# A change to a kernel

A Trainium2 kernel in raw Bass. Each change is traced through the code before it is run; then its result is given, and at the end why.

## The inputs

From the reference program:

~~~python
D_MODEL = 1024
BATCH = 1
SEQ = 1024
DEPTH = 1
GLA_HEADS = 4
GLA_DK = 64
GLA_DV = 128
GLA_KEY_W = GLA_HEADS * GLA_DK
GLA_VAL_W = GLA_HEADS * GLA_DV
GLA_GATE_RANK = 16
GLA_GATE_NORMALIZER = 16.0
GLA_CHUNK = 64
POOL_GROUPS = 4
POOL_WINDOWS = (2, 4, 8, 16)
POOL_W = D_MODEL // 2
POOL_GW = POOL_W // POOL_GROUPS
IN_WIDTHS = (GLA_KEY_W, GLA_KEY_W, GLA_VAL_W, GLA_VAL_W, GLA_GATE_RANK, POOL_W, D_MODEL, D_MODEL)
D_IN = sum(IN_WIDTHS)
N_GROUPS = 4
EXPERTS_PER_GROUP = 8
N_EXPERTS = N_GROUPS * EXPERTS_PER_GROUP
TOP_K_IN_GROUP = 2
D_EXPERT = 256
MOE_BLOCK = 128
NORM_EPS = 1e-6
MIX_WIDTH = D_MODEL
CONV_WIDTH = MIX_WIDTH // 2
ATTN_HEADS = 8
HEAD_DIM = (MIX_WIDTH - CONV_WIDTH) // ATTN_HEADS
ATTN_WIDTH = ATTN_HEADS * HEAD_DIM
CONV_K = 3
DILATED_CONFIGS = ((128, 1), (512, 4), (2048, 16))
Q_BLOCK = 128
NUM_BUCKETS = 32
MAX_DISTANCE = 1024
EPS = 1e-6
NEG = -1e30
_drawn_inputs = setup_inputs
def setup_inputs(seed=0):
    out = dict(first_inputs(seed))
    for name, value in second_inputs(seed + 1).items():
        if name != "x":
            out[name + "_2"] = value
    return out
def setup_inputs(seed=0):
    import zlib
    import numpy as np
    out = dict(_drawn_inputs(seed))
    spreads = {}
    factors = {'b_router_group': 7.763,
     'b_router_expert': 3.416,
     'conv_b_2': 8.0,
     'q_norm_w_2': 8.0,
     'k_norm_w_2': 8.0,
     'rel_bias_2': 3.091}
    for name, (base, spread) in spreads.items():
        noise = np.random.default_rng([zlib.crc32(name.encode()), seed]).standard_normal(out[name].shape)
        drawn = base * np.exp(spread * noise) if base else spread * noise
        out[name] = __import__('jax').numpy.asarray(drawn.astype(out[name].dtype))
    for name, factor in factors.items():
        out[name] = (out[name] * factor).astype(out[name].dtype)
    return out
~~~

## The kernel

This version passes the check below. Parts that the changes do not touch are left out, as marked.

~~~python
import numpy as np
import concourse.bass as bass
from concourse import mybir
F32 = mybir.dt.float32
F32R = mybir.dt.float32r
BF16 = mybir.dt.bfloat16
I32 = mybir.dt.int32
U32 = mybir.dt.uint32
ALU = mybir.AluOpType
ACTF = mybir.ActivationFunctionType
AX_X = mybir.AxisListType.X
P = 128
T = 1024
D = 1024
NT = T // P
KC = D // P
EPS = 1e-6
NEG = -1e30
NE = 32
# ... lines 20 to 23 left out
KB = 1024
NU = 64
TERMS = ((0, 0), (0, 1), (1, 0))
def constants():
# ... lines 28 to 30 left out
    same = (p[:, None] // 64) == (p[None, :] // 64)
# ... lines 32 to 43 left out
    order = ["ident", "cumtri", "blk", "upper", "ones", "inv", "iota", "base", "tok"]
    at, n = {}, 0
    for k in order:
        at[k] = (n, c[k].shape[1])
# ... lines 48 to 75 left out
class Count:
    def __init__(self, nc, name, step):
        self.sem = nc.alloc_semaphore(name)
# ... lines 79 to 82 left out
        self.name, self.pieces, self.sem, self.after = name, pieces, f"w{slot}", after
        self.landed = (self.sem, (name, len(pieces) - 1))
# ... lines 85 to 87 left out
class Kernel:
# ... lines 89 to 104 left out
    def sb(self, name, shape, dt, off):
        return self.nc.alloc_sbuf_tensor_at(name, shape, dt, offset=self.base + off)
# ... lines 107 to 111 left out
    def hit(self, name, key=None, step=1):
        if name not in self.count:
            self.count[name] = Count(self.nc, name, step)
        c = self.count[name]
        c.n += step
        if self.dry:
            c.value[key] = c.n
        assert key is None or c.value[key] == c.n, (name, key)
        return c.sem, step
    def dma(self, name, key=None):
        return self.hit(name, key, 16)
    def at(self, name, key=None):
        if self.dry:
            return None, 0
        return self.count[name].sem, self.count[name].value[key]
# ... lines 127 to 132 left out
    def bank(self, key, n=0):
        if key not in self.banks:
            while self.nbank % 8 + n > 8 or any(self.nbank % 8 + j in self.kept for j in range(n)):
                self.nbank += 1
            self.put(key, self.nbank % 8, n)
            self.nbank += n
        return self.banks[key]
    def put(self, key, b, n):
        if key not in self.banks:
# ... lines 142 to 145 left out
    def emptied(self, key):
        if self.dry:
            return []
        return [self.at(*self.empties[x]) if x in self.empties else
                self.at("act_emptied" if x in self.count["act_emptied"].value else "dve_emptied", x) for x in self.had[key]]
    def add_tile(self, name, pieces, slot, raw, hi, lo, after=None):
        self.tile[name] = Tile(self, name, pieces, slot, raw, hi, lo, after)
# ... lines 153 to 160 left out
    sb = k.sb
# ... lines 162 to 171 left out
    k.stat = sb("stat", [P, 96], F32, o + 6304)
# ... lines 173 to 181 left out
    k.x1d = k.dram("x1d", [T, D])
# ... lines 183 to 186 left out
def block_one(k):
    sb, a = k.sb, k.a
# ... lines 189 to 236 left out
    after = [("full", ends[19])] + [("full", ends[20])] * 3
# ... lines 238 to 295 left out
    k.bf = rt("bf", [1, 32])
    assert o <= 67 * KB
# ... lines 298 to 307 stand in the diff
    return w.rearrange("(p k) n -> p k n", p=P)
def experts(k):
    sb, a = k.sb, k.a
    order = [("g", 0), ("u", 0), ("g", 1), ("u", 1)]
    for e in range(NE):
        if e + 2 < NE:
            order += [("g", e + 2), ("u", e + 2)]
        order.append(("d", e))
    k.worder = order
    k.wat = {x: i for i, x in enumerate(order)}
# ... lines 318 to 331 stand in the diff
    for e in range(NE + 1):
        mine = []
        for _ in range(3):
            if n < len(order) and n - 5 <= (k.wat["g", e + 1] if e + 1 < NE else len(order)):
                mine.append(n)
                n += 1
        k.splits.append(mine)
# ... lines 339 to 350 stand in the diff
            pieces.append([(0, 8, 0, 128, w2[:, o1 + c * P:o1 + (c + 1) * P].rearrange("(k p) n -> p k n", p=P)),
                           (0, 8, 128, 256, w2[:, o2 + c * P:o2 + (c + 1) * P].rearrange("(k p) n -> p k n", p=P))])
# ... lines 353 to 356 left out
    ends += [("qk", 2 * j + 1) for j in range(4)] + [("vz", c, 7) for c in range(4)]
    k.b_ends = ends
    raw, hi, lo = part_bufs(k, "wB", [193 * KB, 169 * KB], [143 * KB, 159 * KB, 175 * KB], [151 * KB, 185 * KB, 183 * KB, 167 * KB])
    for i, p in enumerate(pieces):
        r = 1 if i % 2 and 3 <= i < 12 else 0
        place = {0: (2, 2), 1: (1, 3), 12: (0, 0), 13: (1, 3)}.get(i, (i % 2, i % 2))
# ... lines 363 to 377 stand in the diff
    k.H2 = (k.khi, k.klo)
# ... lines 379 to 391 left out
    k.vs = [sb(f"vs{i}", [P, 256], F32, o) for i, o in enumerate((203 * KB, 204 * KB, 12032, 13056))]
# ... lines 393 to 414 left out
def load_tile(k, sp, name):
    t = k.tile[name]
    for j, (k0, k1, c0, c1, src) in enumerate(t.pieces):
        sp.dma_start(t.raw[:, k0:k1, c0:c1], src).then_inc(*k.dma(t.sem, (name, j)))
def round_tile(k, act, name):
    t = k.tile[name]
    act.wait_ge(*(k.at("w_scaled", name) if name[0] == "B" else k.at(*t.landed)))
    if t.after:
        act.wait_ge(*k.at(*t.after))
    act.activation(t.hi[:, 0:t.kk, 0:t.cc], t.raw[:, 0:t.kk, 0:t.cc], ACTF.Copy).then_inc(*k.hit("w_hi", name))
def scale_tile(k, dve, name):
    t = k.tile[name]
    dve.wait_ge(*k.at(*t.landed))
    dve.tensor_tensor(t.raw[:], t.raw[:], fa(k.vecs[:, 24:25], [(1, 8), (0, 256)]), ALU.mult).then_inc(*k.hit("w_scaled", name))
def rest_tile(k, dve, name):
    t = k.tile[name]
    dve.wait_ge(*k.at("w_hi", name))
    dve.tensor_tensor(t.lo[:, 0:t.kk, 0:t.cc], t.raw[:, 0:t.kk, 0:t.cc], t.hi[:, 0:t.kk, 0:t.cc],
                      ALU.subtract).then_inc(*k.hit("w_lo", name))
def product_channels(k, pe, key, name, c0, X, nk, k0=0, parts=((0, 512), (512, 512))):
# ... lines 435 to 441 left out
def product_tokens(k, pe, key, name, lhs, order=tuple(range(KC))):
    t, bk = k.tile[name], k.bank(key, 1)
    for c in order:
        for j, (x, w) in enumerate(TERMS):
            ins = pe.matmul(k.ps[:, bk, 0:256], lhs(x, c), (t.hi, t.lo)[w][:, c, :],
                            start=(c == order[0] and j == 0), stop=(c == order[-1] and j == 2))
    return ins
# ... lines 449 to 470 left out
        pe.wait_ge(*k.at("w_lo", ("A", tile)))
# ... lines 472 to 477 left out
        pe.wait_ge(*k.at("w_lo", ("A", tile)))
# ... lines 479 to 541 left out
    key = ("inc", c4)
# ... lines 543 to 556 left out
        key = ("r", c, i)
# ... lines 558 to 581 left out
    key = ("pm", g)
# ... lines 583 to 590 left out
    key = ("st", i)
# ... lines 592 to 600 left out
    key = ("o", i)
# ... lines 602 to 619 left out
    key = ("ot", i)
# ... lines 621 to 646 left out
def tensor_out(k, pe):
    def out_proj(i, tt):
        key = ("op", i, tt)
        pe.wait_ge(*k.at("w_lo", ("O", tt)))
# ... lines 651 to 656 left out
        product_tokens(k, pe, key, ("O", tt), lhs).then_inc(*k.hit("full", key))
# ... lines 658 to 669 left out
    def rows(i):
        pe.wait_ge(*k.at("rows_vector", ("row_onehot", i)))
# ... lines 672 to 677 left out
    for i in range(NT + 1):
# ... lines 679 to 698 left out
        if i > 0:
# ... lines 700 to 703 left out
            ins.then_inc(*k.hit("logits", i - 1))
# ... lines 705 to 707 left out
    pe.wait_ge(*k.at("rows_vector", "counted"))
# ... lines 709 to 715 left out
def tensor_up(k, pe, q, s, parts):
    for c in range(KC):
        for j, (x, w) in enumerate(TERMS):
# ... lines 719 to 724 stand in the diff
    v = k.sgm[q][:].rearrange("p (f j) -> p j f", j=2)
    for j in range(2):
        ins = pe.transpose(k.ps[:, 4, j * P:(j + 1) * P], v[:, j, :], k.ident)
    return ins
def tensor_down(k, pe, q, parts):
    wv = [x[:].rearrange("p (j h q) n -> p j h (q n)", j=2, h=2) for x in parts]
    for half in range(2):
        for f in range(2):
            for j, (x, w) in enumerate(TERMS):
# ... lines 734 to 736 left out
def tensor_experts(k, pe):
    def turn(e):
        pe.wait_ge(*k.at(f"xg{e % 3}_in", e))
        if e > 1:
            pe.wait_ge(*k.at("xT_lo", e - 1))
        tensor_turn_rows(k, pe, e % 3, turned_bank(e)).then_inc(*k.hit("xg_turned", e))
    def up(e):
        q = e % 2
        pe.wait_ge(*k.at("xT_lo", e))
        if e >= 2:
            pe.wait_ge(*k.at("gated", e - 2))
        for s, kind in enumerate("gu"):
            t = k.tile[kind, e]
            pe.wait_ge(*k.at("w_lo", t.name))
            tensor_up(k, pe, q, s, (t.hi, t.lo)).then_inc(*k.hit("e_used", t.name))
# ... lines 752 to 758 left out
    def down(e):
# ... lines 760 to 764 left out
        pe.wait_ge(*k.at("w_lo", t.name))
        tensor_down(k, pe, e % 2, (t.hi, t.lo)).then_inc(*k.hit("e_used", t.name))
    pe.wait_ge(*k.at("dve_emptied", ("rows",)))
    pe.wait_ge(*k.at("rows_vector", "overflow_known"))
# ... lines 769 to 778 left out
    up(NE - 1)
    down(NE - 2)
# ... lines 781 to 788 stand in the diff
    ins.then_inc(*k.hit("o_tensor", "o_rows"))
    pe.wait_ge(*k.at("o_tables", "o_rows_known"))
# ... lines 791 to 806 left out
def tensor_last_norm(k, pe):
    def turn(i):
        key = ("hs", i)
        bk = k.bank(key, 2)
        for t in k.emptied(key):
            pe.wait_ge(*t)
        pe.wait_ge(*k.at("scaled", ("hs_scaled", i)))
# ... lines 814 to 832 stand in the diff
        for m in range(2):
            key = ("c", 2 * n + m)
            for t in k.bank(key, 2) * 0 or k.emptied(key):
                pe.wait_ge(*t)
            product_channels(k, pe, key, ("B", n), m * P, k.H2, KC).then_inc(*k.hit("full", key))
    for j in range(9):
        if j < 8:
            name, key = ("B", 8 + j // 2), ("qk", j)
            k.put(key, 2 * (j % 3), 2)
            for t in k.emptied(key):
                pe.wait_ge(*t)
            pe.wait_ge(*k.at("w_lo", name))
            product_channels(k, pe, key, name, (j % 2) * P, k.H2, KC).then_inc(*k.hit("full", key))
        if j > 0:
            key = ("ms", j - 1)
            bs = k.put(key, 6, 2)
            for t in k.emptied(key):
# ... lines 850 to 855 left out
    for c in range(2, 4):
        name = ("B", 12 + c)
        pe.wait_ge(*k.at("w_lo", name))
        for i in range(NT):
# ... lines 860 to 862 left out
            product_tokens(k, pe, key, name, lambda x, d: k.H2[x][:, d, i * P:(i + 1) * P]).then_inc(*k.hit("full", key))
# ... lines 864 to 1005 left out
def scalar_pre_decay(k, act, hf):
# ... lines 1007 to 1009 left out
    act.activation(flat(k.eb[:]), bps, ACTF.Exp, scale=1.0 / 16).then_inc(*k.hit("gate_scalar", ("decay", hf)))
    act.wait_ge(*k.at("gate_vector", ("end_gap", hf)))
    act.activation(k.e_[:], k.e_[:], ACTF.Exp, scale=1.0 / 16).then_inc(*k.hit("gate_scalar", ("end_decay", hf)))
    act.activation(k.a_[:], bps, ACTF.Exp, scale=-1.0 / 16).then_inc(*k.hit("act_emptied", ("b", hf)))
# ... lines 1014 to 1017 left out
def scalar_gla(k, act):
    def rows(c, i):
        key = ("r", c, i)
# ... lines 1021 to 1027 left out
    for i in range(NT):
# ... lines 1029 to 1035 left out
        for h in range(4):
            act.activation(k.osc[i % 2][:, h * P:(h + 1) * P], k.ps[:, ob + h % 2, (h // 2) * P:(h // 2 + 1) * P], ACTF.Square,
                           accum_out=k.stat[:, 16 + 4 * i + h:17 + 4 * i + h]).then_inc(*k.hit("squared", ("o_squared", (i, h))))
        act.wait_ge(*k.at("inverted", ("o_inverse", i)))
        s = k.stat[:, 16 + 4 * i:20 + 4 * i]
        act.activation(s, s, ACTF.Sqrt).then_inc(*k.hit("rooted", ("o_root", i)))
# ... lines 1042 to 1044 left out
    for g in range(4):
        if g == 2:
            scalar_split_o(k, act, NT - 1)
        key = ("pm", g)
        act.wait_ge(*k.at("full", key))
        bk = k.bank(key)
        act.activation(k.mhi[:, g, :], flat(k.ps[:, bk:bk + 2, :]), ACTF.Copy, scale=k.vecs[:, g:g + 1]).then_inc(*k.hit("hi_made", ("m_hi", g)))
# ... lines 1052 to 1055 left out
def scalar_branches(k, act):
    act.wait_ge(*k.at("dve_emptied", ("pm", 3)))
    for tt in range(4):
        if tt < 3:
            round_tile(k, act, ("A", 18 + tt))
        else:
            round_tile(k, act, ("O", 0))
# ... lines 1063 to 1065 left out
            act.activation(k.ghi[:, m, :], k.sg[0][m % 2][:], ACTF.Copy).then_inc(*k.hit("hi_made", ("merged_hi", m)))
def scalar_out(k, act):
# ... lines 1068 to 1073 stand in the diff
            if n >= 2:
                act.wait_ge(*k.at("logits", n - 2))
# ... lines 1076 to 1078 left out
        if i < NT:
            act.wait_ge(*k.at("dve_emptied", ("op", i, 3)))
            if i >= 2:
                act.wait_ge(*k.at("full", ("h2", i - 2)))
                act.wait_ge(*k.at(f"h2d{i % 2}_out", i - 2))
            act.wait_ge(*k.at("w_lo", ("O", 3)))
# ... lines 1085 to 1090 stand in the diff
        act.wait_ge(*k.at("xg_turned", e))
        if e >= 2:
            act.wait_ge(*k.at("e_used", ("u", e - 2)))
        bk = turned_bank(e)
        act.activation(k.xT[q][0][:], k.ps[:, bk:bk + 2, :].rearrange("p b (k t) -> p (b k) t", t=P), ACTF.Copy).then_inc(*k.hit("xT_hi", e))
    def gate(e):
        q = e % 2
        act.wait_ge(*k.at("e_used", ("u", e)))
# ... lines 1099 to 1101 left out
    def act_turned(e):
        q = e % 2
        act.wait_ge(*k.at("act_turned", e))
        if e >= 2:
# ... lines 1106 to 1126 stand in the diff
        for j, n in enumerate(k.splits[e]):
            if j == len(k.splits[e]) - 1 and e + 2 < NE:
                turned(e + 2)
            round_tile(k, act, k.worder[n])
        if e == NE - 2:
# ... lines 1132 to 1134 left out
            round_tile(k, act, ("B", 12))
            down(e)
        elif e == NE - 1:
            act_turned(e)
            round_tile(k, act, ("B", 13))
# ... lines 1140 to 1144 left out
            if e >= 1:
                down(e - 1)
# ... lines 1147 to 1154 stand in the diff
    act.wait_ge(*k.at("o_tensor", ("o_turned", j)))
    act.activation(k.xT[0][0][:], k.ps[:, 0:2, :].rearrange("p b (k t) -> p (b k) t", t=P), ACTF.Copy).then_inc(*k.hit("o_scalar", ("o_xT_hi", j)))
# ... lines 1157 to 1159 left out
    act.activation(k.aT[0][0][:], k.ps[:, 4, 0:256].rearrange("p (j t) -> p j t", j=2), ACTF.Copy).then_inc(*k.hit("o_scalar", ("o_aT_hi", j)))
    act.wait_ge(*k.at("o_tensor", ("o_down", j)))
# ... lines 1162 to 1184 stand in the diff
        act.wait_ge(*k.at("full", ("hs", i)))
        bk = k.bank(("hs", i))
        act.activation(k.khi[:, :, i * P:(i + 1) * P], k.ps[:, bk:bk + 2, :].rearrange("p b (k t) -> p (b k) t", t=P),
                       ACTF.Copy).then_inc(*k.hit("hi_made", ("hs_hi", i)))
# ... lines 1189 to 1203 stand in the diff
    values(NT - 1)
def take_tokens(k, act, c, i, n):
    key = ("vz", c, i)
    if n >= 4:
        act.wait_ge(*k.at(f"vz{n % 4}_out", n - 4))
# ... lines 1209 to 1212 left out
def scalar_project2(k, act):
# ... lines 1214 to 1219 left out
    for c in range(4):
        round_tile(k, act, ("B", 2 * c + 1))
# ... lines 1222 to 1224 left out
        round_tile(k, act, ("B", 2 * c + 2))
# ... lines 1226 to 1233 left out
    for j in range(9):
        if j < 8:
            if j % 2 == 0:
                round_tile(k, act, ("B", 9 + j // 2 if j < 6 else 14))
# ... lines 1238 to 1240 left out
            act.activation(k.sq[:], src, ACTF.Square).then_inc(*k.hit("qk_squared", j))
        if j > 0:
# ... lines 1243 to 1246 left out
            act.activation(k.rs[:], src, ACTF.Sqrt, bias=k.vecs[:, 23:24]).then_inc(*k.hit("act_emptied", ("ms", n)))
# ... lines 1248 to 1250 left out
            round_tile(k, act, ("B", 15))
        for i in range(NT):
            take_tokens(k, act, c, i, 8 * c + i)
def scalar_attention(k, act):
    act.wait_ge(*k.at("full", ("vz", 3, 7)))
    t = k.tile["C", 0]
    for u in range(NU + 6):
# ... lines 1258 to 1268 left out
        if 48 <= u < 56:
            if u == 48:
                act.wait_ge(*k.at(t.sem, (t.name, 0)))
# ... lines 1272 to 1402 left out
    key = ("inc", c4)
# ... lines 1404 to 1438 left out
        key = ("pm", g)
# ... lines 1440 to 1455 left out
def vector_gla_out(k, dve, i):
    dve.wait_ge(*k.at("squared", ("o_squared", (i, 3))))
# ... lines 1458 to 1487 left out
def vector_out(k, dve):
    def take(i, tt):
        key = ("op", i, tt)
# ... lines 1491 to 1495 left out
    for i in range(1, 4):
        rest_tile(k, dve, ("O", i))
# ... lines 1498 to 1503 left out
    for i in range(NT + 1):
        if i < NT:
            take(i, 1)
# ... lines 1507 to 1512 stand in the diff
            rstd(k, dve, k.stat[:, 48 + i:49 + i], 1.0 / D, ("h2_inverse", i))
# ... lines 1514 to 1516 left out
            dve.scalar_tensor_tensor(k.h2[i % 2][:], k.x1[:, i, :], k.stat[:, 48 + i:49 + i], k.g2b[:], ALU.mult,
# ... lines 1518 to 1521 left out
def vector_route(k, dve, i):
# ... lines 1523 to 1527 left out
    dve.wait_ge(*k.at("logits", i))
# ... lines 1529 to 1551 left out
def vector_rank(k, dve, i):
# ... lines 1553 to 1562 left out
    dve.tensor_scalar(k.rowhot[:, i % 2, 1, :], k.cs("iota"), k.rank[:, i, 1:2], None, ALU.is_equal).then_inc(*k.hit("rows_vector", ("row_onehot", i)))
def vector_rows(k, dve):
# ... lines 1565 to 1573 left out
    dve.tensor_copy(k.row3[:, 0:3], k.rtok[:, 0:3]).then_inc(*k.hit("rows_vector", "first_rows"))
    dve.tensor_tensor(k.rowi[:, 0:NE], k.rtok[:], k.none_i[:], ALU.add).then_inc(*k.hit("rows_vector", "gather_rows"))
# ... lines 1576 to 1581 left out
    dve.tensor_copy(k.ovi[:, 16:17], k.bf[:, 0:1]).then_inc(*k.hit("rows_vector", "count_known"))
    dve.tensor_copy(k.total[:], tot).then_inc(*k.hit("rows_vector", "overflow_known"))
# ... lines 1584 to 1633 left out
def vector_experts(k, dve):
# ... lines 1635 to 1637 left out
    def turned(e):
        q = e % 2
        dve.wait_ge(*k.at("xT_hi", e))
        bk = turned_bank(e)
        dve.tensor_tensor(k.xT[q][1][:], k.ps[:, bk:bk + 2, :].rearrange("p b (k t) -> p (b k) t", t=P), k.xT[q][0][:],
                          ALU.subtract).then_inc(*k.hit("xT_lo", e))
# ... lines 1644 to 1647 left out
    def act_turned(e):
        q = e % 2
        dve.wait_ge(*k.at("aT_hi", e))
# ... lines 1651 to 1667 stand in the diff
        for j, n in enumerate(k.splits[e]):
            if j == len(k.splits[e]) - 1 and e + 2 < NE:
                turned(e + 2)
            rest_tile(k, dve, k.worder[n])
# ... lines 1672 to 1674 left out
            scale_tile(k, dve, ("B", 12))
            scale_tile(k, dve, ("B", 13))
            gate(e + 1)
            down(e)
        elif e == NE - 1:
            act_turned(e)
            rest_tile(k, dve, ("B", 12))
# ... lines 1682 to 1696 left out
    rest_tile(k, dve, ("B", 13))
    scale_tile(k, dve, ("B", 0))
# ... lines 1699 to 1706 stand in the diff
        dve.tensor_tensor(k.olo_w[s][:], k.oraw[s % 2][:], k.ohi_w[s][:], ALU.subtract).then_inc(*k.hit("o_vector", ("o_w_lo", (j, s))))
# ... lines 1708 to 1716 left out
    dve.tensor_copy(k.ya[0][:, 512:1024], k.ps[:, 6, :]).then_inc(*k.hit("o_vector", ("o_ya_second", j)))
    dve.wait_ge(*k.at("o_ya_out", j))
def vector_last_norm(k, dve):
# ... lines 1720 to 1722 left out
    def first(i):
        q = i % 2
        dve.wait_ge(*k.at(f"x{i}", "sum"))
        dve.wait_ge(*k.at(f"yg0{q}_in", i))
        dve.scalar_tensor_tensor(k.xr[i][:], k.yg[0][q][:], k.wgt[:, i, 0:1], k.xr[i][:], ALU.mult,
                                 ALU.add).then_inc(*k.hit("combined", (i, 0)))
    def second(i):
# ... lines 1730 to 1732 left out
        if i >= 2:
            dve.wait_ge(*k.at("squared", ("x2_squared", i - 2)))
            dve.wait_ge(*k.at("x2_gained", i - 2))
        dve.scalar_tensor_tensor(k.ug[q][:], k.yg[1][q][:], k.wgt[:, i, 1:2], k.xr[i][:], ALU.mult,
                                 ALU.add).then_inc(*k.hit("combined", (i, 1)))
        dve.wait_ge(*k.at("combined", (i, 1)))
        if i == 0:
            dve.wait_ge(*k.at("gfb_in"))
        dve.tensor_tensor(k.xr[i][:], k.ug[q][:], k.gfb[:], ALU.mult).then_inc(*k.hit("x2_gained", i))
    def norms(i):
        s1, s2, both = k.stat[:, 64 + 2 * i:65 + 2 * i], k.stat[:, 65 + 2 * i:66 + 2 * i], k.stat[:, 64 + 2 * i:66 + 2 * i]
        dve.wait_ge(*k.at("squared", ("ug_squared", i)))
        dve.wait_ge(*k.at("squared", ("x2_squared", i)))
# ... lines 1746 to 1748 left out
    def turned(i):
        bk = k.bank(("hs", i))
        dve.wait_ge(*k.at("hi_made", ("hs_hi", i)))
        dve.tensor_tensor(k.klo[:, :, i * P:(i + 1) * P], k.ps[:, bk:bk + 2, :].rearrange("p b (k t) -> p (b k) t", t=P),
                          k.khi[:, :, i * P:(i + 1) * P], ALU.subtract).then_inc(*k.hit("dve_emptied", ("hs", i)))
    first(0)
    second(0)
    first(1)
# ... lines 1757 to 1767 stand in the diff
def vector_project2(k, dve):
    def V(ins):
# ... lines 1770 to 1782 left out
    for c in range(4):
        rest_tile(k, dve, ("B", 2 * c + 1))
        scale_tile(k, dve, ("B", 2 * c + 2))
# ... lines 1786 to 1793 left out
        rest_tile(k, dve, ("B", 2 * c + 2))
        if c > 0:
            scale_tile(k, dve, ("B", 2 * c + 3))
# ... lines 1797 to 1805 left out
            scale_tile(k, dve, ("B", 3))
# ... lines 1807 to 1813 left out
            rest_tile(k, dve, ("B", 9 + j // 2 if j < 6 else 14))
            if j < 6:
                scale_tile(k, dve, ("B", 10 + j // 2 if j < 4 else 14))
# ... lines 1817 to 1833 left out
    scale_tile(k, dve, ("B", 15))
    rest_tile(k, dve, ("B", 15))
def vector_attention(k, dve):
# ... lines 1837 to 1845 left out
    for u in range(NU + 6):
# ... lines 1847 to 1880 left out
        if 49 <= u <= 56:
# ... lines 1882 to 1884 left out
            if c == 7:
                ins.then_inc(*k.hit("w_lo", t.name))
# ... lines 1887 to 1895 left out
def vector_final(k, dve):
    dve.wait_ge(*k.at("attended", NU - 1))
    for tt in range(4):
        if tt < 3:
            rest_tile(k, dve, ("C", tt + 1))
        for i in range(NT):
# ... lines 1902 to 1907 left out
            dve.scalar_tensor_tensor(k.ost[q][:], k.x3[tt % 2][:, i, :], k.stat[:, 64 + 2 * i:65 + 2 * i], k.ps[:, k.bank(key), 0:256],
                                     ALU.mult, ALU.add).then_inc(*k.hit("dve_emptied", key))
def gpsimd_first(k, pool):
    pool.wait_ge(*k.at("dve_emptied", ("bias",)))
    pool.dma_start(k.gad, k.ex[:]).then_inc(*k.dma("gad_out"))
    pool.wait_ge(*k.at("full", ("u", 3)))
    for j in range(16):
        pool.wait_ge(*k.at("act_emptied", ("gate", j)))
        pool.dma_start(k.sgd[j * P:(j + 1) * P, :], k.stage[j % 2][:]).then_inc(*k.dma(f"sg{j % 2}_out", j))
    for i in range(NT):
        pool.wait_ge(*k.at("scaled", ("h2_scaled", i)))
        pool.dma_start(k.h2d[i * P:(i + 1) * P, :], k.h2[i % 2][:]).then_inc(*k.dma(f"h2d{i % 2}_out", i))
def gpsimd_gather(k, pool, s, rows):
    return pool.indirect_dma_start(k.xg[s][:], None, k.h2d, bass.IndirectOffsetOnAxis(rows, 0), bounds_check=T - 1, oob_is_err=False)
def gpsimd_scatter(k, pool, q, block):
    return pool.indirect_dma_start(k.y2d, bass.IndirectOffsetOnAxis(k.rowy[:, block:block + 1], 0), k.ya[q][:], None,
                                   bounds_check=2 * T - 1, oob_is_err=False)
def gpsimd_experts(k, pool):
    def gather(e):
        pool.wait_ge(*k.at("xg_turned", e - 3))
        gpsimd_gather(k, pool, e % 3, k.rowi[:, e:e + 1]).then_inc(*k.dma(f"xg{e % 3}_in", e))
    def scatter(e):
# ... lines 1930 to 1937 stand in the diff
    for e in range(3):
        gpsimd_gather(k, pool, e, k.row3[:, e:e + 1]).then_inc(*k.dma(f"xg{e}_in", e))
    pool.wait_ge(*k.at("rows_vector", "gather_rows"))
    pool.wait_ge(*k.at("dve_emptied", ("rows",)))
    pool.wait_ge(*k.at("rows_vector", "overflow_known"))
    gather(3)
    gather(4)
    for e in range(NE + 1):
        if e + 5 < NE:
# ... lines 1947 to 1954 stand in the diff
    gpsimd_gather(k, pool, 0, k.rowi[:, NE + j:NE + j + 1]).then_inc(*k.dma("o_xg_in", j))
    pool.wait_ge(*k.at("o_scalar", ("o_ya_first", j)))
    pool.wait_ge(*k.at("o_vector", ("o_ya_second", j)))
    gpsimd_scatter(k, pool, 0, NE + j).then_inc(*k.dma("o_ya_out", j))
    pool.wait_ge(*k.at("o_ya_out", j))
def store_tokens(k, pool, c, i, n):
    pool.wait_ge(*k.at("act_emptied", ("vz", c, i)))
    dst = (k.vd if c < 2 else k.zd)[i * P:(i + 1) * P, (c % 2) * 256:(c % 2) * 256 + 256]
    pool.dma_start(dst, k.vs[n % 4][:]).then_inc(*k.dma(f"vz{n % 4}_out", n))
def gpsimd_second(k, pool):
# ... lines 1965 to 1967 left out
    for c in range(4):
        pool.wait_ge(*k.at("hi_made", ("yc_hi", c)))
        pool.wait_ge(*k.at("conv_vector", ("yc_lo", c)))
        pool.dma_start(k.ycd[0, c * P:(c + 1) * P, :], k.yh[:].bitcast(F32)).then_inc(*k.dma("yh_out", c))
        pool.dma_start(k.ycd[1, c * P:(c + 1) * P, :], k.yl[:].bitcast(F32)).then_inc(*k.dma("yl_out", c))
# ... lines 1973 to 1975 left out
    pool.wait_ge(*k.at("full", ("vz", 3, 7)))
# ... lines 1977 to 1981 left out
    for tt in range(4):
        for i in range(NT):
            q, n = i % 4, 8 * tt + i
            pool.wait_ge(*k.at("dve_emptied", ("f", tt, i)))
            pool.dma_start(k.out[i * P:(i + 1) * P, tt * 256:tt * 256 + 256], k.ost[q][:]).then_inc(*k.dma(f"out{q}", n))
    for q in range(4):
        pool.wait_ge(*k.at(f"out{q}", 28 + q))
def sync_first(k, sp):
    a = k.a
    for i in range(4):
        sp.dma_start(k.xt[i][:], a["x"][i * P:(i + 1) * P, :]).then_inc(*k.dma(f"x{i}", "in"))
    load_tile(k, sp, ("A", 0))
    for i in range(4, NT):
        sp.dma_start(k.xt[i][:], a["x"][i * P:(i + 1) * P, :]).then_inc(*k.dma(f"x{i}", "in"))
# ... lines 1996 to 2006 left out
    for j, (dst, src) in enumerate(small):
        sp.dma_start(dst, src, allow_slow_non_contiguous=j in (3, 4, 5, 10)).then_inc(*k.dma("small_in", j))
    for j, (dst, src) in enumerate(((k.oh, a["c_onehot"]), (k.ex, a["c_extra"]), (k.rb2, a["rel_bias_2"]))):
        sp.dma_start(dst[:], src).then_inc(*k.dma("relin_in", j))
    for i in range(1, 19):
        sp.wait_ge(*k.at("w_lo", ("A", i - 1)))
        load_tile(k, sp, ("A", i))
def sync_branches(k, sp):
    def gates(m):
        for s in range(2):
# ... lines 2017 to 2019 left out
            sp.dma_start(k.sg[s][m % 2][:], k.sgd[j * P:(j + 1) * P, :]).then_inc(*k.dma(f"sgl{s}{m % 2}_in", m))
# ... lines 2021 to 2025 left out
    for tt in range(4):
        if tt < 2:
            sp.wait_ge(*k.at("w_lo", ("A", 18 + tt)))
            load_tile(k, sp, ("A", 19 + tt))
        if tt == 3:
            load_tile(k, sp, ("O", 0))
            sp.wait_ge(*k.at("w_lo", ("A", 20)))
            load_tile(k, sp, ("O", 1))
# ... lines 2034 to 2038 left out
    for i in range(NT):
        sp.dma_start(k.x1[:, i, :], k.a["x"][i * P:(i + 1) * P, :]).then_inc(*k.dma(f"x{i}", "res"))
    for i in range(2, 4):
        sp.wait_ge(*k.at("w_lo", ("O", i - 2)))
        load_tile(k, sp, ("O", i))
    sp.wait_ge(*k.at("lo_made", ("merged_lo", 7)))
    sp.dma_start(k.wr[:], k.a["w_router"].rearrange("(k p) n -> p k n", p=P)).then_inc(*k.dma("router_in", 0))
    sp.dma_start(k.brb[:], k.a["b_router"].partition_broadcast(P)).then_inc(*k.dma("router_in", 1))
    sp.dma_start(k.g2b[:], k.a["norm2_g"].partition_broadcast(P)).then_inc(*k.dma("router_in", 2))
# ... lines 2048 to 2078 stand in the diff
        sp.wait_ge(*k.at("o_tables", "slots_known"))
    ereg = k.nc.values_load(k.ovi[0:1, j:j + 1], engines=(sp.engine,), min_val=0, max_val=NE - 1) if not k.dry else 0
    for s, kind in enumerate("gud"):
        if s == 2:
            sp.wait_ge(*k.at("o_vector", ("o_w_lo", (j, 0))))
        w = k.wsrc[kind][bass.ds(ereg, 1), :, :].rearrange("o d n -> (o d) n")
        sp.dma_start(k.oraw[s % 2][:], w_view(kind, w)).then_inc(*k.dma(f"o_w{s}_in", j))
    sp.wait_ge(*k.at("o_ya_out", j))
def sync_second(k, sp):
# ... lines 2088 to 2102 stand in the diff
        sp.wait_ge(*k.at("scaled", ("hs_scaled", i)))
    load_tile(k, sp, ("B", 1))
    sp.wait_ge(*k.at("w_lo", ("B", 1)))
    load_tile(k, sp, ("B", 2))
    sp.wait_ge(*k.at("full", k.b_ends[1]))
    load_tile(k, sp, ("B", 3))
    for n in range(4, 12):
        sp.wait_ge(*k.at("w_lo", ("B", n - 2)))
        load_tile(k, sp, ("B", n))
    for n in (14, 15):
        sp.wait_ge(*k.at("w_lo", ("B", 10 if n == 14 else 14)))
        load_tile(k, sp, ("B", n))
# ... lines 2115 to 2117 left out
    for h in range(8):
        sp.dma_start(k.tb[h][:, 0:256], bass.AP(k.gad.tensor, h * nb + 1, [[1, 4], [4, 32], [1, 256]])).then_inc(*k.dma(f"tb{h}_in", 0))
        sp.dma_start(k.tb[h][:, 256:736], bass.AP(k.gad.tensor, h * nb + NGA + 1, [[0, 4], [1, 32], [1, 480]])).then_inc(*k.dma(f"tb{h}_in", 1))
    sp.wait_ge(*k.at("full", k.b_ends[14]))
    for q in range(4):
        sp.wait_ge(*k.at(f"vz{q}_out", 12 + q))
    sp.dma_start(k.va[64:128, 0, :], k.vd[0:64, :]).then_inc(*k.dma("va_in", 0))
    sp.dma_start(k.va8[0:64, :], k.vd[T - 64:T, :]).then_inc(*k.dma("va_in", 1))
    sp.dma_start(k.va[:, 1:8, :], k.vd[64:T - 64, :].rearrange("(c p) n -> p c n", p=P)).then_inc(*k.dma("va_in", 2))
    for c in range(2):
        sp.dma_start(k.vc[:].rearrange("q (r c) n -> q r c n", c=2)[:, :, c, :],
                     k.vd[512 * c:512 * c + 512, :].rearrange("(q r) n -> q r n", r=4)).then_inc(*k.dma("vc_in", c))
    sp.wait_ge(*k.at("full", ("vz", 3, 7)))
    for q in range(4):
        sp.wait_ge(*k.at(f"vz{q}_out", 28 + q))
    def z_load(blk):
        sp.dma_start(k.zr[blk % 2][:], bass.AP(k.zd.tensor, blk * P * 512, [[512, 4], [2048, 32], [1, 512]])).then_inc(*k.dma(f"zr{blk % 2}_in", blk))
    z_load(0)
    z_load(1)
    for u in range(NU + 5):
# ... lines 2138 to 2140 left out
        if u == NU - 1:
            sp.wait_ge(*k.at("biased", u))
            for c in range(4):
                for s in range(2):
                    sp.dma_start(k.yc[:, s, :, 256 * c:256 * c + 256].bitcast(F32),
                                 k.ycd[s, :, 256 * c:256 * c + 256].rearrange("(k p) t -> p k t", p=P)).then_inc(*k.dma(f"yc{c}_in", s))
# ... lines 2147 to 2151 left out
    def x3_load(tt):
        sp.dma_start(k.x3[tt % 2][:], k.x2d[:, tt * 256:tt * 256 + 256].rearrange("(i p) d -> p i d", p=P)).then_inc(*k.dma(f"x3l{tt % 2}_in", tt))
# ... lines 2154 to 2156 left out
    for tt in range(2):
        sp.wait_ge(*k.at("w_lo", ("C", tt)))
# ... lines 2159 to 2229 left out
    pe, act, dve, pool, sp = nc.tensor, nc.scalar, nc.vector, nc.gpsimd, nc.sync
# ... lines 2231 to 2259 left out
    at, table, mask, onehot, extra = constants()
# ... lines 2261 to 2281 left out
    at, arr = arrays_of({k: np.asarray(v) for k, v in inputs.items()})
# ... lines 2283 to 2286 left out
~~~

## The check

Each version is built for the chip and then run in the instruction-level simulator with its race detector on. The run must end, and the outputs must be finite and agree with the reference within bounds. A version can fail by a data race, a semaphore race, a deadlock, NaN or inf, wrong values, a read of memory that it has not written, or a refusal by the build. The simulator fills memory that was never written with NaN and refuses most reads of bytes that still belong to an earlier tile.

## Change 1, to the kernel above

~~~diff
--- before.py
+++ after.py
@@ -298,10 +298,10 @@
     o = 51 * KB
     k.inrow = rt("inrow", [P, 16, P])
     assert o <= 59 * KB
-    o = 87 * KB
+    o = 79 * KB
     k.inblk = rt("inblk", [P, 16, NOV])
     k.be = rt("be", [1, 16, 32])
-    assert o <= 91 * KB
+    assert o <= 83 * KB
 def w_view(kind, w):
     if kind == "d":
         return w.rearrange("(p j) (q n) -> p (j q) n", j=2, n=256)
@@ -318,14 +318,12 @@
     k.wsrc = {"g": a["w_exp_gate"], "u": a["w_exp_up"], "d": a["w_exp_down"]}
     slots = [111 * KB, 143 * KB, 159 * KB, 175 * KB, 95 * KB]
     k.eraw, k.ehi, k.elo = part_bufs(k, "wE", [x * KB for x in (15, 23, 31, 39, 127, 135, 67, 87)], slots, [x + 8 * KB for x in slots])
-    land = [k.sb(f"wE_first{i}", [P, 8, 256], F32, x + 8 * KB) for i, x in enumerate(slots)]
+    land = k.sb("wE_first", [P, 8, 256], F32, slots[0] + 8 * KB)
     for i, (kind, e) in enumerate(order):
-        k.add_tile((kind, e), [(0, 8, 0, 256, w_view(kind, k.wsrc[kind][e]))], (i - 5) % 8, k.eraw[(i - 5) % 8] if i >= 5 else land[i],
-                   k.ehi[i % 5], k.elo[i % 5], ("e_used", order[i - 5]) if i >= 5 else None)
-        if i < 5:
-            sem = "w_pair" if i < 2 else "w_three"
-            k.tile[kind, e].sem, k.tile[kind, e].landed = sem, (sem, (order[1 if i < 2 else 4], 0))
-    k.oraw = [k.eraw[2], k.eraw[3]]
+        free = ("e_used", order[i - 5]) if i >= 5 else ("full", ("op", NT - 1, 0 if i == 0 else 3))
+        k.add_tile((kind, e), [(0, 8, 0, 256, w_view(kind, k.wsrc[kind][e]))], (i - 1) % 8 if i else "first", k.eraw[(i - 1) % 8] if i else land,
+                   k.ehi[i % 5], k.elo[i % 5], free)
+    k.oraw = [k.eraw[6], k.eraw[7]]
     k.ohi_w = [k.ehi[0], k.ehi[4], k.sb("wE_hi_o", [P, 8, 256], F32R, 127 * KB)]
     k.olo_w = [k.elo[0], k.elo[4], k.sb("wE_lo_o", [P, 8, 256], F32R, 135 * KB)]
     k.splits, n = [], 5
@@ -339,12 +337,12 @@
     assert n == len(order)
     k.xg = [sb(f"xg{i}", [P, D], F32, 47 * KB + i * 4 * KB) for i in range(3)]
     k.xT = [[sb(f"xT{x}{i}", [P, KC, P], F32R, (59, 191)[i] * KB + x * 4 * KB) for x in range(2)] for i in range(2)]
-    k.ya = [sb(f"ya{i}", [P, D], F32, 199 * KB + i * 4 * KB) for i in range(2)]
+    k.ya = [sb(f"ya{i}", [P, D], F32, x * KB) for i, x in enumerate((199, 203, 75))]
     k.sgm = [sb(f"sgm{i}", [P, 256], F32, 79 * KB + i * KB) for i in range(2)]
     k.aT = [[sb(f"aT{x}{i}", [P, 2, P], F32R, 81 * KB + (2 * i + x) * KB) for x in range(2)] for i in range(2)]
 def block_two(k):
     sb, w2, order = k.sb, k.a["w_in_2"], k.worder
-    k.gfb = sb("gfb", [P, D], F32, 75 * KB)
+    k.gfb = sb("gfb", [P, D], F32, 55 * KB)
     pieces = []
     for c in range(4):
         for o1, o2 in ((0, 1024), (512, 1536)):
@@ -363,15 +361,14 @@
         free = {0: None, 1: ("full", ("vz", 1, 7)), 2: ("full", ("vz", 1, 7)), 3: ("full", ends[1]), 12: ("e_used", order[-5]),
                 13: ("e_used", order[-4]), 14: ("full", ends[10]), 15: ("full", ends[11])}.get(i, ("full", ends[i - 2]))
         if i in (12, 13, 0):
-            n = len(order) - 5 + (12, 13, 0).index(i)
+            n = len(order) - 1 + (12, 13, 0).index(i)
             slot, here = n % 8, k.eraw[n % 8]
         else:
             slot, here = 3 - 2 * r, raw[r]
         k.add_tile(("B", i), p, slot, here, hi[place[0]], lo[place[1]], ("e_used", order[-3]) if i == 0 else free)
-    k.xr = [sb(f"xr{i}", [P, D], F32, x * KB) for i, x in enumerate((15, 19, 23, 27, 67, 71, 191, 195))]
-    k.yg = [[sb(f"yg{j}{i}", [P, D], F32, 31 * KB + (2 * j + i) * 4 * KB) for i in range(2)] for j in range(2)]
+    k.xr = [sb(f"xr{i}", [P, D], F32, x * KB) for i, x in enumerate((31, 35, 39, 43, 67, 71, 191, 195))]
+    k.yg = [[sb(f"yg{j}{i}", [P, D], F32, 15 * KB + (2 * i + j) * 4 * KB) for i in range(2)] for j in range(2)]
     k.hs = [sb(f"hs{i}", [P, D], F32, 47 * KB + i * 4 * KB) for i in range(2)]
-    k.junk = sb("junk", [P, D], F32, 55 * KB)
     k.ug = [sb(f"ug{i}", [P, D], F32, 59 * KB + i * 4 * KB) for i in range(2)]
     k.khi = sb("khi", [P, KC, T], F32R, 79 * KB)
     k.klo = sb("klo", [P, KC, T], F32R, 111 * KB)
@@ -719,6 +716,8 @@
             ins = pe.matmul(k.ps[:, 2 + q, s * 256:s * 256 + 256], k.xT[q][x][:, c, :], parts[w][:, c, :],
                             start=(c == 0 and j == 0), stop=(c == KC - 1 and j == 2))
     return ins
+def ya_out(e):
+    return f"ya{e % 3}_out"
 def turned_bank(e):
     return 5 if e == 1 else 0
 def tensor_turn_act(k, pe, q):
@@ -781,8 +780,7 @@
     turn_act(NE - 1)
     down(NE - 1)
 def tensor_overflow_rows(k, pe):
-    pe.wait_ge(*k.at("ya0_out", NE - 2))
-    pe.wait_ge(*k.at("ya1_out", NE - 1))
+    pe.wait_ge(*k.at(ya_out(NE - 1), NE - 1))
     pe.wait_ge(*k.at("o_tables", "slots_known"))
     for n in range(16):
         ins = pe.matmul(k.ps[:, 0, 0:NOV], k.inrow[:, n, :], k.inblk[:, n, :], start=(n == 0), stop=(n == 15))
@@ -814,19 +812,19 @@
         for c in range(KC):
             ins = pe.transpose(k.ps[:, bk + c // 4, (c % 4) * P:(c % 4 + 1) * P], k.hs[i % 2][:, c * P:(c + 1) * P], k.ident)
         ins.then_inc(*k.hit("full", key))
-    def values(i):
+    def values(c, i):
         pe.wait_ge(*k.at("dve_emptied", ("hs", i)))
-        for c in range(2):
-            name, key = ("B", 12 + c), ("vz", c, i)
-            pe.wait_ge(*k.at("w_lo", name))
-            for t in k.bank(key, 1) * 0 or k.emptied(key):
-                pe.wait_ge(*t)
-            product_tokens(k, pe, key, name, lambda x, d: k.H2[x][:, d, i * P:(i + 1) * P]).then_inc(*k.hit("full", key))
+        name, key = ("B", 12 + c), ("vz", c, i)
+        pe.wait_ge(*k.at("w_lo", name))
+        for t in k.bank(key, 1) * 0 or k.emptied(key):
+            pe.wait_ge(*t)
+        product_tokens(k, pe, key, name, lambda x, d: k.H2[x][:, d, i * P:(i + 1) * P]).then_inc(*k.hit("full", key))
     turn(0)
     for i in range(NT):
+        values(0, i)
         if i + 1 < NT:
             turn(i + 1)
-        values(i)
+        values(1, i)
 def tensor_project2(k, pe):
     for n in range(8):
         pe.wait_ge(*k.at("w_lo", ("B", n)))
@@ -1068,6 +1066,8 @@
     for i in range(1, 4):
         round_tile(k, act, ("O", i))
     for i in range(NT + 1):
+        if i == NT:
+            round_tile(k, act, k.worder[1])
         if i > 0:
             n = i - 1
             act.wait_ge(*k.at("full", ("h2", n)))
@@ -1085,6 +1085,8 @@
             act.activation(k.h2[i % 2][:], k.x1[:, i, :], ACTF.Square, accum_out=k.stat[:, 48 + i:49 + i]).then_inc(*k.hit("squared", ("h2_squared", i)))
             act.wait_ge(*k.at("inverted", ("h2_inverse", i)))
             act.activation(k.stat[:, 48 + i:49 + i], k.stat[:, 48 + i:49 + i], ACTF.Sqrt).then_inc(*k.hit("rooted", ("h2_root", i)))
+            if i == 3:
+                round_tile(k, act, k.worder[0])
 def scalar_experts(k, act):
     def turned(e):
         q = e % 2
@@ -1106,21 +1108,18 @@
             act.wait_ge(*k.at("e_used", ("d", e - 2)))
         act.activation(k.aT[q][0][:], k.ps[:, 4, 0:256].rearrange("p (j t) -> p j t", j=2), ACTF.Copy).then_inc(*k.hit("aT_hi", e))
     def down(e):
-        q = e % 2
+        q = e % 3
         act.wait_ge(*k.at("e_used", ("d", e)))
-        if e >= 2:
-            act.wait_ge(*k.at(f"ya{q}_out", e - 2))
+        if e >= 3:
+            act.wait_ge(*k.at(ya_out(e - 3), e - 3))
         act.activation(k.ya[q][:, 0:512], k.ps[:, 5, :], ACTF.Copy).then_inc(*k.hit("ya_first", e))
-    for n in range(2):
+    for n in (2, 3):
         round_tile(k, act, k.worder[n])
     act.wait_ge(*k.at("route_vector", ("routed", NT - 1)))
     act.activation(k.gx[:], k.gx[:], ACTF.Exp).then_inc(*k.hit("route_scalar", "group_exp"))
     act.activation(k.w12[:, 1, :], k.w12[:, 1, :], ACTF.Exp).then_inc(*k.hit("route_scalar", "expert_exp"))
-    act.wait_ge(*k.at("logits", NT - 1))
-    for n in range(2, 5):
-        round_tile(k, act, k.worder[n])
-    act.wait_ge(*k.at("rows_vector", "overflow_known"))
     turned(0)
+    round_tile(k, act, k.worder[4])
     turned(1)
     gate(0)
     for e in range(NE + 1):
@@ -1147,8 +1146,7 @@
     round_tile(k, act, ("B", 0))
 def scalar_overflow(k, act, j):
     if j == 0:
-        act.wait_ge(*k.at("ya0_out", NE - 2))
-        act.wait_ge(*k.at("ya1_out", NE - 1))
+        act.wait_ge(*k.at(ya_out(NE - 1), NE - 1))
     for s in range(3):
         act.wait_ge(*k.at(f"o_w{s}_in", j))
         act.activation(k.ohi_w[s][:], k.oraw[s % 2][:], ACTF.Copy).then_inc(*k.hit("o_scalar", ("o_w_hi", (j, s))))
@@ -1162,23 +1160,21 @@
     act.activation(k.ya[0][:, 0:512], k.ps[:, 5, :], ACTF.Copy).then_inc(*k.hit("o_scalar", ("o_ya_first", j)))
     act.wait_ge(*k.at("o_ya_out", j))
 def scalar_last_norm(k, act):
-    def square(i):
+    def squares(i):
         act.wait_ge(*k.at("combined", (i, 1)))
-        if i > 0:
-            act.wait_ge(*k.at("squared", ("ug_squared", i - 1)))
-        act.activation(k.junk[:], k.ug[i % 2][:], ACTF.Square, scale=1.0 / 32,
+        if i >= 2:
+            act.wait_ge(*k.at("full", ("hs", i - 2)))
+        act.activation(k.hs[i % 2][:], k.ug[i % 2][:], ACTF.Square, scale=1.0 / 32,
                        accum_out=k.stat[:, 64 + 2 * i:65 + 2 * i]).then_inc(*k.hit("squared", ("x2_squared", i)))
-    def square_gained(i):
         act.wait_ge(*k.at("x2_gained", i))
         act.wait_ge(*k.at("squared", ("x2_squared", i)))
-        act.activation(k.junk[:], k.xr[i][:], ACTF.Square, scale=1.0 / 32,
+        act.activation(k.hs[i % 2][:], k.xr[i][:], ACTF.Square, scale=1.0 / 32,
                        accum_out=k.stat[:, 65 + 2 * i:66 + 2 * i]).then_inc(*k.hit("squared", ("ug_squared", i)))
     def scaled(i):
         act.wait_ge(*k.at("inverted", ("x3_inverse", i)))
         s = k.stat[:, 64 + 2 * i:66 + 2 * i]
         act.activation(s, s, ACTF.Sqrt).then_inc(*k.hit("rooted", ("x3_root", i)))
-        if i >= 2:
-            act.wait_ge(*k.at("full", ("hs", i - 2)))
+        act.wait_ge(*k.at("squared", ("ug_squared", i)))
         act.wait_ge(*k.at("rooted", ("x3_root", i)))
         act.activation(k.hs[i % 2][:], k.xr[i][:], ACTF.Copy, scale=k.stat[:, 65 + 2 * i:66 + 2 * i]).then_inc(*k.hit("scaled", ("hs_scaled", i)))
     def turned(i):
@@ -1189,15 +1185,14 @@
     def values(i):
         for c in range(2):
             take_tokens(k, act, c, i, 2 * i + c)
-    square(0)
-    square_gained(0)
+    act.activation(k.stat[:, 95:96], k.stat[:, 48:49], ACTF.Sqrt)
+    squares(0)
     scaled(0)
     for i in range(NT):
         if i + 1 < NT:
-            square(i + 1)
+            squares(i + 1)
         turned(i)
         if i + 1 < NT:
-            square_gained(i + 1)
             scaled(i + 1)
         if i > 0:
             values(i - 1)
@@ -1507,6 +1502,10 @@
             take(i, 2)
         if i >= 2:
             vector_rank(k, dve, i - 2)
+        if i == 4:
+            rest_tile(k, dve, k.worder[0])
+        if i == NT:
+            rest_tile(k, dve, k.worder[1])
         if i < NT:
             take(i, 3)
             dve.wait_ge(*k.at("squared", ("h2_squared", i)))
@@ -1651,17 +1650,15 @@
         dve.tensor_tensor(k.aT[q][1][:], k.ps[:, 4, 0:256].rearrange("p (j t) -> p j t", j=2), k.aT[q][0][:],
                           ALU.subtract).then_inc(*k.hit("aT_lo", e))
     def down(e):
-        q = e % 2
+        q = e % 3
         dve.wait_ge(*k.at("e_used", ("d", e)))
-        if e >= 2:
-            dve.wait_ge(*k.at(f"ya{q}_out", e - 2))
+        if e >= 3:
+            dve.wait_ge(*k.at(ya_out(e - 3), e - 3))
         dve.tensor_copy(k.ya[q][:, 512:1024], k.ps[:, 6, :]).then_inc(*k.hit("ya_second", e))
-    rest_tile(k, dve, k.worder[0])
-    rest_tile(k, dve, k.worder[1])
+    rest_tile(k, dve, k.worder[2])
     turned(0)
-    rest_tile(k, dve, k.worder[2])
+    rest_tile(k, dve, k.worder[3])
     turned(1)
-    rest_tile(k, dve, k.worder[3])
     rest_tile(k, dve, k.worder[4])
     gate(0)
     for e in range(NE + 1):
@@ -1699,8 +1696,7 @@
     rest_tile(k, dve, ("B", 0))
 def vector_overflow(k, dve, j):
     if j == 0:
-        dve.wait_ge(*k.at("ya0_out", NE - 2))
-        dve.wait_ge(*k.at("ya1_out", NE - 1))
+        dve.wait_ge(*k.at(ya_out(NE - 1), NE - 1))
         vector_overflow_rows(k, dve)
     for s in range(3):
         dve.wait_ge(*k.at("o_scalar", ("o_w_hi", (j, s))))
@@ -1757,11 +1753,11 @@
     norms(0)
     second(1)
     for i in range(NT):
-        turned(i)
         if i + 2 < NT:
             first(i + 2)
         if i + 1 < NT:
             norms(i + 1)
+        turned(i)
         if i + 2 < NT:
             second(i + 2)
     scale_tile(k, dve, ("B", 1))
@@ -1930,8 +1926,8 @@
         pool.wait_ge(*k.at("ya_first", e))
         pool.wait_ge(*k.at("ya_second", e))
         if e > 0:
-            pool.wait_ge(*k.at(f"ya{(e - 1) % 2}_out", e - 1))
-        gpsimd_scatter(k, pool, e % 2, e).then_inc(*k.dma(f"ya{e % 2}_out", e))
+            pool.wait_ge(*k.at(ya_out(e - 1), e - 1))
+        gpsimd_scatter(k, pool, e % 3, e).then_inc(*k.dma(ya_out(e), e))
     for i in (6, 7):
         pool.wait_ge(*k.at(f"h2d{i % 2}_out", i))
     pool.wait_ge(*k.at("rows_vector", "first_rows"))
@@ -1947,8 +1943,7 @@
             gather(e + 5)
         if e >= 1:
             scatter(e - 1)
-    pool.wait_ge(*k.at("ya0_out", NE - 2))
-    pool.wait_ge(*k.at("ya1_out", NE - 1))
+    pool.wait_ge(*k.at(ya_out(NE - 1), NE - 1))
 def gpsimd_overflow(k, pool, j):
     if j == 0:
         pool.wait_ge(*k.at("o_tables", "o_rows_known"))
@@ -2048,31 +2043,32 @@
     for i in range(NT):
         sp.wait_ge(*k.at("dve_emptied", ("op", i, 3)))
         sp.dma_start(k.x1d[i * P:(i + 1) * P, :], k.x1[:, i, :]).then_inc(*k.dma(f"x{i}", "x1"))
+        if i == 0:
+            load_tile(k, sp, k.worder[0])
         if i >= 3 and i % 2:
             early_tile(k, sp, i // 2 - 1)
 def early_tile(k, sp, j):
     for i in (2 * j, 2 * j + 1):
         sp.wait_ge(*k.at("scaled", ("h2_scaled", i)))
         sp.wait_ge(*k.at(f"x{i}", "x1"))
-    load_tile(k, sp, k.worder[5 + j])
+    load_tile(k, sp, k.worder[1 + j])
 def sync_experts(k, sp):
-    for n in range(5):
+    early_tile(k, sp, 3)
+    for n in (5, 6):
         load_tile(k, sp, k.worder[n])
-    for e in range(3):
+    for e in range(2):
         sp.wait_ge(*k.at(f"xg{e}_in", e))
-    early_tile(k, sp, 3)
-    sp.dma_start(k.gfb[:], k.a["norm_f_g"].partition_broadcast(P)).then_inc(*k.dma("gfb_in"))
     sp.wait_ge(*k.at("logits", NT - 1))
     names = k.worder + [("B", 12), ("B", 13), ("B", 0)]
-    for n in range(9, len(names)):
-        if n >= 13:
+    for n in range(7, len(names)):
+        if n >= 9:
             sp.wait_ge(*k.at("w_lo", names[n - 8]))
         load_tile(k, sp, names[n])
-    sp.wait_ge(*k.at("w_lo", ("d", NE - 2)))
-    for i in range(NT):
-        if i == 6:
-            sp.wait_ge(*k.at("e_used", ("u", NE - 1)))
-        sp.dma_start(k.xr[i][:], k.x1d[i * P:(i + 1) * P, :]).then_inc(*k.dma(f"x{i}", "sum"))
+    sp.wait_ge(*k.at("xg_turned", NE - 3))
+    sp.dma_start(k.gfb[:], k.a["norm_f_g"].partition_broadcast(P)).then_inc(*k.dma("gfb_in"))
+    sum_load(k, sp, 0)
+def sum_load(k, sp, i):
+    sp.dma_start(k.xr[i][:], k.x1d[i * P:(i + 1) * P, :]).then_inc(*k.dma(f"x{i}", "sum"))
 def sync_overflow(k, sp, j):
     if j == 0:
         sp.wait_ge(*k.at("w_lo", ("B", 0)))
@@ -2088,15 +2084,19 @@
     def choices(i):
         for j in range(2):
             sp.dma_start(k.yg[j][i % 2][:], k.y2d[j * T + i * P:j * T + (i + 1) * P, :]).then_inc(*k.dma(f"yg{j}{i % 2}_in", i))
-    sp.wait_ge(*k.at("ya0_out", NE - 2))
-    sp.wait_ge(*k.at("ya1_out", NE - 1))
-    sp.wait_ge(*k.at("w_lo", ("B", 12)))
+    sp.wait_ge(*k.at(ya_out(NE - 1), NE - 1))
+    sp.wait_ge(*k.at("w_lo", ("B", 13)))
     choices(0)
+    sum_load(k, sp, 1)
+    sp.wait_ge(*k.at("w_lo", ("B", 0)))
     choices(1)
+    sum_load(k, sp, 2)
     for i in range(NT):
         sp.wait_ge(*k.at("x2_gained", i))
         if i + 2 < NT:
             choices(i + 2)
+        if i + 3 < NT:
+            sum_load(k, sp, i + 3)
         sp.dma_start(k.x2d[i * P:(i + 1) * P, :], k.xr[i][:]).then_inc(*k.dma(f"x{i}", "x2"))
     for i in (6, 7):
         sp.wait_ge(*k.at(f"x{i}", "x2"))
~~~

### Trace

1. The hunks in order.
 - `inblk`, `be` move from 87 to 79 KB.
 - Expert weight tiles: tile 0 lands in `wE_first` at 119 KB with its own semaphore; tile i≥1 uses `eraw[(i-1)%8]` and `w{(i-1)%8}`; all get a `free` wait; `oraw` becomes `eraw[6]`, `eraw[7]`.
 - `ya` gets a third buffer at 75 KB; `gfb` moves from 75 to 55 KB.
 - B 12, 13, 0 slots come from `len(order) - 1`; `xr[0..3]` move to 31, 35, 39, 43 KB; `yg` goes to 15..31 KB; `junk` goes.
 - `ya_out(e)` names `ya{e%3}_out`; overflow entry waits use only `NE - 1`.
 - `tensor_last_norm`: `values(c, i)` is split around `turn(i + 1)`.
 - `scalar_out`/`vector_out` round worder 0 and 1; expert prologues shift.
 - ACT and DVE `down` use three `ya`; the last norm squares into `hs` instead of `junk`; DVE `turned` goes after `norms`.
 - Pool scatter uses three buffers.
 - Sync: worder[0] is loaded early, `early_tile` loads `1 + j`, the reuse loop starts at 7, `gfb` and `sum_load(0)` end `sync_experts`, and the other sums move to `sync_second`.

2. Tile 0. ACT at i == 3 runs `round_tile(k, act, k.worder[0])`, whose `after` is `("full", ("op", 7, 0))`. Could that deadlock at i = 3? The loop in `vector_out` takes only columns 1, 2, 3 per i, which suggests that column 0 is done before the loop. The PE lines are left out, so this cannot be closed in full. `lo` and `land` are both at 119 KB, so the subtraction is in place, element on element, with `w_hi` waited first.

3. Tiles 1 to 4. `early_tile(j)` waits for `h2_scaled` and the x1 store of rows 2j and 2j+1, then loads worder[1+j] into `eraw[j]`, at 15, 23, 31, 39 KB. The old code loaded worder[5+j] into the same `eraw[j]` after the same waits. Who still uses 127 to 143 KB when tiles 5 and 6 land, before the `logits` wait, is in lines left out.

4. The reuse loop: `for n in range(7, len(names))`, wait from n ≥ 9 on `w_lo` of names[n-8]. Tiles 7 and 8 take `eraw[6]` and `eraw[7]` for the first time. Tile 9 takes `eraw[0]`, last used by tile 1: names[1]. A middle trip: tile 50 uses 49%8 = 1, and tile 42 uses 41%8 = 1. The order has 4 + 30·3 + 2 = 96 names. B 12 has n = 95, slot 7, and sits at names index 96, so it waits on names[88], slot 87%8 = 7. B 13 is slot 0 and B 0 is slot 1, at index 98, waiting on names[90]. The loop is consistent.

5. `ya`. ACT and DVE wait for `ya_out(e - 3)` before writing `ya[e%3]`. Does waiting only on scatter 31 cover 30? Pool's scatter(e) waits `ya_out(e - 1)` before it issues, so scatter 31 starts after 30 has landed; this closes.

6. `gfb` at 55 KB is `xg[2]`. The last expert with e%3 == 2 is 29 = NE - 3. `sp.wait_ge(*k.at("xg_turned", NE - 3))` stands before the load, so the PE's last read of that buffer is done. This closes against `xg`. Against `inrow`, which starts at 51 KB with `[P, 16, P]`: at 4 bytes it is 8192 bytes, 51 to 59 KB, the figure the assert allows. If the overflow pass is entered and writes `inrow` then, it would land on a `gfb` already loaded. The writing lines, the dtype default and the condition are left out, so this remains only a suspicion.

7. `sum_load(k, sp, 0)` at the end of `sync_experts` writes `xr[0]`, 31 to 35 KB. That range is the first half of `eraw[2]` (31 to 39 KB). Which tile is last in `eraw[2]`? Tiles with (i-1)%8 == 2: 3, 11, ..., 91. Index 4 + 3e is `("g", e + 2)`, so 91 is e = 29: `("g", 31)`. Its raw bytes are written by its load, read by ACT in `round_tile`, and read again by DVE in `rest_tile`.

8. When is tile 91 consumed? The splits: n starts at 5 and is taken while n - 5 <= wat["g", e+1]. At e = 0 that is 5, 6, 7; at e = 1 it is 8, 9; then wat is 1 + 3e, so n runs to 6 + 3e. At e = 28 the last is 90; at e = 29 they are 91, 92, 93. So `("g", 31)` is rounded, then subtracted, in iteration 29.

9. What does sync wait for before `sum_load(0)`? Its last `w_lo` wait is names[90] = `("d", 28)`, at n = 98, met in iteration 28. Then `xg_turned` of 29. Could `xg_turned` 29 imply `w_lo` of tile 91? ACT itself waits for it inside `turned(e + 2)` at e = 27, and only later, at e = 29, reaches the round of tile 91. The turn therefore must finish before that round and cannot follow from it. The removed line `sp.wait_ge(*k.at("w_lo", ("d", NE - 2)))`, index 94, was what put every sum load after the `w_lo` of 91. Nothing printed replaces it.

10. Could the queue itself order it? The load of tile 91 and the `xr[0]` load are both issued from sync, seven tile loads apart, but that orders nothing: the Trainium skill (DMA: Bandwidth & Descriptors) says that completion is not FIFO per issuing engine and that only the completion semaphore orders. Sync never waits on tile 91's landing. So the `xr[0]` write is unordered with the tile's own DMA write and with both engine reads. On the likely schedule sync gets there in iteration 28, before ACT's read in iteration 29, so the x1 rows would also replace gate weights of expert 31.

11. The rest. `sum_load(1)` at 35 KB follows `w_lo` of B 13, after tile 91. `choices(0)` at 15 to 23 KB follows `w_lo` of B 13, which lies there; `choices(1)` at 23 to 31 KB follows B 0. `hs` as scratch: `squares(i)` waits `full` of `("hs", i - 2)`, and `scaled` waits `ug_squared`. The DVE order first, norms, turned closes: norms(i+1) needs only ACT's squares(i+1), issued before ACT's turned(i). The lone Sqrt into `stat[:, 95:96]` is within the 96 columns.

12. Weighing. The unordered DMA into `xr[0]` over the raw bytes of `("g", 31)` holds on every run, with no dependence on routing. The `inrow`/`gfb` overlap is conditional and later. Wrong values would follow the first fault, but the race detector should report the pair first. The forecast is a data race in SBUF at 31 to 35 KB, between the sum load and tile 91's load or reads.

Verdict before the run: it fails with a data race (chance of passing: 5 in 100).

### Result

The version failed with a data race.

~~~text
RaceCondition: Single-core race (core 0)
WRITE(xr0_228) without proper synchronization with prior op WRITE(wE_raw2_183) that updates w2 to 192, but this WRITE only waited on w2 >= 176. Both are SDMA packets (numbered per (queue, engine) ring, over the whole run, in the order their producers registered them): prior is packets on HWDGE queue of SP (qSPDynamicHW) engines 0,1,2,3,4,5,6,7,8,9,10,11,12,13,14,15 (#179 on engine 0); current is packets on HWDGE queue of SP (qSPDynamicHW) engines 0,1,2,3,4,5,6,7,8,9,10,11,12,13,14,15 (#189 on engine 0): same ring (engine 0), but no packet from #179 up to (not including) #189 carries DMB or WB, [cut]
Prior Instruction I-10188 :  SP DMACopy wait:S[w_lo]>=109 out=[dt.float32@wE_raw2_183_set:[[2048, 128], [1, 2048]]] in=[dt.float32@in_w_exp_gate_set+8126464:[[2048, 128], [1, 2048]]] queue=qSPDynamicHW mode=Copy oob_is_err=True cce_op=AluOpType.bypass single_packet=False ant_dge_precooked=True  update:S[w2]+=16
Current Instruction I-10206 :  SP DMACopy out=[dt.float32@xr0_228_set:[[1024, 128], [1, 1024]]] in=[dt.float32@x1d_set:[[1024, 128], [1, 1024]]] queue=qSPDynamicHW mode=Copy oob_is_err=True cce_op=AluOpType.bypass single_packet=False ant_dge_precooked=True  update:S[x0]+=16
~~~

## Trying a fix

Step 9 found it. The prior load, I-10188, is tile 91, `("g", 31)`: 8126464 is 31 × 262144, and w2 reaches 192 at its twelfth tile. `xr0_228` knew 176, eleven. Step 6's overlap of `gfb` with `inrow`, likely written in the overflow pass, is mended too.

~~~diff
--- before.py
+++ after.py
@@ -2065,6 +2065,5 @@
             sp.wait_ge(*k.at("w_lo", names[n - 8]))
         load_tile(k, sp, names[n])
-    sp.wait_ge(*k.at("xg_turned", NE - 3))
-    sp.dma_start(k.gfb[:], k.a["norm_f_g"].partition_broadcast(P)).then_inc(*k.dma("gfb_in"))
+    sp.wait_ge(*k.at("w_lo", ("g", NE - 1)))
     sum_load(k, sp, 0)
 def sum_load(k, sp, i):
@@ -2086,4 +2085,5 @@
             sp.dma_start(k.yg[j][i % 2][:], k.y2d[j * T + i * P:j * T + (i + 1) * P, :]).then_inc(*k.dma(f"yg{j}{i % 2}_in", i))
     sp.wait_ge(*k.at(ya_out(NE - 1), NE - 1))
+    sp.dma_start(k.gfb[:], k.a["norm_f_g"].partition_broadcast(P)).then_inc(*k.dma("gfb_in"))
     sp.wait_ge(*k.at("w_lo", ("B", 13)))
     choices(0)
~~~

The `w_lo` of tile 91 follows its landing, ACT's round and DVE's subtraction, so `xr[0]` is free. All tile loads of `names` are issued before that wait, so it cannot starve DVE. `gfb` now loads after scatter 31 and any overflow pass, past the last use of `xg[2]` and `inrow`; DVE still waits for `gfb_in`. What remains is a fault in the last norm that the early stop hid, with some lines left out. Chance of passing: 82 in 100.

The patched version passed the check.

The run confirms the wait on `("g", NE - 1)` for the reported pair; the patched version was not run on a chip. The patch cures the fault. No run tested the `gfb` hunk alone: it guesses at left-out lines, as does the forecast's "past the last use" of `inrow`, and gives up that load's overlap with the experts. Another place to mend, not run, is to put `sum_load(k, sp, 0)` beside `sum_load(k, sp, 1)`, after the wait on `w_lo` of `("B", 13)`.

## Why change 1 failed

The deciding rule is in the Trainium skill (DMA: Bandwidth & Descriptors): a shared engine or queue does not order one DMA's write after another's, and only the full completion semaphore shows that data has landed. Before the change, the removed wait on `("d", NE - 2)` preceded every sum load and so covered the last gate tile. A chip could be harmed: x1 rows can replace the gate weights before they are read, or the late weights can corrupt `xr[0]` (not run).

The trace in hindsight. Right cause; step 9 decided it, with steps 7 and 8 supplying the slot and the iteration, and those hold.

Step 10's timing, "On the likely schedule", is a guess; the message names the two DMA writes, and the overwriting of weights before their reads was not run. Steps 2, 3 and 6 rested on left-out lines. Step 6's `inrow`/`gfb` overlap remains in the addresses, but the patched version loads `gfb` in `sync_second`. Whether the overflow pass was entered is not shown, so the pass neither confirms that doubt nor proves the move needed.

To carry over. When a buffer moves and a wait ahead of its load is removed, find the last tile in the new bytes by slot arithmetic and require a wait that covers its landing and both reads. A place later on the same DMA queue is not such a wait.
